# A change to a kernel

A Trainium2 kernel in raw Bass. Each change is traced through the code before it is run; then its result is given, and at the end why.

## The inputs

From the reference program:

~~~python
D_MODEL = 1024
BATCH = 1
SEQ = 512
DEPTH = 1
DEC_BATCH = 8
DEC_SEQ = 1
PAST_LEN = 4096
PAGE_SIZE = 128
N_HEADS_A = 4
DK_A = 128
DV_A = 256
MLSTM_CHUNK = 128
D_B = 1024
N_GROUPS_B = 4
DG_B = D_B // N_GROUPS_B
CHUNK_B = 128
D_FF = 2816
CONV_W = 3
EPS = 1e-6
P_IN = 2 * N_HEADS_A * DK_A + 2 * N_HEADS_A * DV_A + 2 * N_HEADS_A + 2 * D_B + 2 * D_MODEL
kernel_name = "hybrid_mlstm_gmlp_convffn_step"
_drawn_inputs = setup_inputs
def setup_inputs(seed: int = 0) -> dict:
    key = jax.random.key(seed)
    ks = jax.random.split(key, 24)
    nrm = jax.random.normal
    f32 = jnp.float32
    inp = {}
    inp['x_prompt'] = nrm(ks[0], (BATCH, SEQ, D_MODEL), f32)
    inp['x_sample'] = nrm(ks[1], (DEC_BATCH, DEC_SEQ, D_MODEL), f32)
    inp['state_mlstm_C'] = 0.5 * nrm(ks[2], (DEPTH, DEC_BATCH, N_HEADS_A, DV_A, DK_A), f32)
    inp['state_mlstm_n'] = 0.5 * nrm(ks[3], (DEPTH, DEC_BATCH, N_HEADS_A, DK_A), f32)
    inp['state_mlstm_m'] = nrm(ks[4], (DEPTH, DEC_BATCH, N_HEADS_A), f32)
    inp['state_ffn_conv'] = nrm(ks[5], (DEPTH, DEC_BATCH, CONV_W - 1, 2 * D_FF), f32)
    inp['w_in'] = nrm(ks[6], (DEPTH, D_MODEL, P_IN), f32) * D_MODEL ** -0.5
    inp['b_igate'] = -1.0 + 0.1 * nrm(ks[7], (DEPTH, N_HEADS_A), f32)
    inp['b_fgate'] = 3.0 + 0.1 * nrm(ks[8], (DEPTH, N_HEADS_A), f32)
    inp['g_norm1'] = 1.0 + 0.05 * nrm(ks[9], (DEPTH, D_MODEL), f32)
    inp['g_vnorm'] = 1.0 + 0.05 * nrm(ks[10], (DEPTH, D_B), f32)
    inp['w_spatial'] = 0.5 * nrm(ks[11], (DEPTH, N_GROUPS_B, CHUNK_B, CHUNK_B), f32) * CHUNK_B ** -0.5
    inp['b_spatial'] = 1.0 + 0.1 * nrm(ks[12], (DEPTH, N_GROUPS_B, CHUNK_B), f32)
    inp['w_branch_a'] = nrm(ks[13], (DEPTH, N_HEADS_A * DV_A, D_MODEL), f32) * (N_HEADS_A * DV_A) ** -0.5
    inp['w_branch_b'] = nrm(ks[14], (DEPTH, D_B, D_MODEL), f32) * D_B ** -0.5
    inp['w_out'] = nrm(ks[15], (DEPTH, D_MODEL, D_MODEL), f32) * D_MODEL ** -0.5
    inp['g_norm2'] = 1.0 + 0.05 * nrm(ks[16], (DEPTH, D_MODEL), f32)
    inp['w_up'] = nrm(ks[17], (DEPTH, D_MODEL, 2 * D_FF), f32) * D_MODEL ** -0.5
    inp['conv_w'] = nrm(ks[18], (DEPTH, CONV_W, 2 * D_FF), f32) * CONV_W ** -0.5
    inp['conv_b'] = 0.02 * nrm(ks[19], (DEPTH, 2 * D_FF), f32)
    inp['w_down'] = nrm(ks[20], (DEPTH, D_FF, D_MODEL), f32) * D_FF ** -0.5
    inp['g_final'] = 1.0 + 0.05 * nrm(ks[21], (D_MODEL,), f32)
    return inp
def setup_inputs(seed=0):
    import zlib
    import numpy as np
    out = dict(_drawn_inputs(seed))
    spreads = {}
    factors = {'conv_b': 4.364}
    for name, (base, spread) in spreads.items():
        noise = np.random.default_rng([zlib.crc32(name.encode()), seed]).standard_normal(out[name].shape)
        drawn = base * np.exp(spread * noise) if base else spread * noise
        out[name] = __import__('jax').numpy.asarray(drawn.astype(out[name].dtype))
    for name, factor in factors.items():
        out[name] = (out[name] * factor).astype(out[name].dtype)
    return out
~~~

## The kernel

This version passes the check below. Parts that the changes do not touch are left out, as marked.

~~~python
from contextlib import ExitStack
import concourse.bass as bass
from concourse import mybir
F32 = mybir.dt.float32
F32R = mybir.dt.float32r
ALU = mybir.AluOpType
ACT = mybir.ActivationFunctionType
AX_X = mybir.AxisListType.X
P = 128
D_MODEL, SEQ, NB = 1024, 512, 8
NH, DK, DV = 4, 128, 256
NG, D_FF, CONV_W = 4, 2816, 3
# ... lines 13 to 18 stand in the diff
DVA = DV + 1
BIG = -3.0e38
S_GATE = 0
S_VB = S_GATE + 1
S_Q = S_VB + 8
S_U = S_Q + NH
S_K = S_U + 8
S_V = S_K + NH
S_O = S_V + 8
S_BY = S_O + 8
S_AY = S_BY + 16
S_WO = S_AY + 16
S_UP = S_WO + 8
S_DN = S_UP + 2 * FT
DN_CUTS = (0, 8, 15, 22)
N_SLOTS = S_DN + 3 * KT
Y_DVE = 5
B_VB, B_SP, B_K, B_V, B_UNIT = 0, 8, 16, 20, 28
ROWB = 2 * NH * DK
ROW = ROWB + 4 * NH
class At:
    def __init__(self, c, i=None, s=0):
        self.c, self.i, self.s = c, i, s
    def __call__(self, extra=0):
        return self.c + extra if self.i is None else self.i * self.s + (self.c + extra)
    def half(self, extra=0):
        return self.c // 2 + extra if self.i is None else self.i * (self.s // 2) + (self.c // 2 + extra)
    def plus(self, k):
        return At(self.c + k, self.i, self.s)
def hybrid_layer(nc, ins, outs):
    with ExitStack() as ctx:
# ... lines 50 to 53 left out
        def at(name, shape, offset, dt=F32):
            return nc.alloc_sbuf_tensor_at(name, shape, dt, offset=base + offset)
        def sb(name, shape, dt=F32):
            return ctx.enter_context(nc.sbuf_tensor(name, shape, dt))
# ... lines 58 to 77 stand in the diff
        d_arg = at("d_arg", [P, SEQ], 5 * XB + 12288)
        d_exp = at("d_exp", [P, SEQ], 5 * XB + 14336)
        srows = at("srows", [NB, ROW], 4 * XB + 8320)
        tq = [at(f"tq{t}", [P, KT, DK], 4 * XB + 8320 + 4160 * t) for t in range(2)]
        n_s = at("n_s", [NB, NH * DK], 4 * XB + 12480)
        n_t = at("n_t", [NB, NH * DK], 4 * XB + 14528)
        hah = at("hah", [P, KT, TOK], 4 * XB, F32R)
        hal = at("hal", [P, KT, TOK], 5 * XB, F32R)
        so = at("so", [P, KT, TOK], 5 * XB)
# ... lines 87 to 91 left out
        up = [at(f"up{t}", [P, 2 + TOK], F0 + 6688 + 2112 * t) for t in range(2)]
        conv = [at(f"conv{t}", [P, TOK], F0 + 10912 + 2080 * t) for t in range(2)]
        silu = at("silu", [P, TOK], F0 + 15072)
        rbc2 = at("rbc2", [P, TOK], F0 + 17152)
# ... lines 96 to 100 left out
        merged = at("merged", [P, KT, TOK], M0)
        x1 = at("x1", [P, KT, TOK], M0)
        Q0 = 7 * XB
        qT = at("qT", [P, NH, TOK], Q0)
# ... lines 105 to 111 left out
        bcum = at("bcum", [NH, SEQ], G0 + 6240)
        mmax = at("mmax", [NH, SEQ], G0 + 8288)
        g3 = at("g3", [P, SEQ], G0 + 10336)
# ... lines 115 to 121 stand in the diff
        wlo = [at(f"wlo{t}", [P, KT * P], R0 + 16384 + 4096 * t, F32R) for t in range(2)]
# ... lines 123 to 136 left out
        ftmp = [nc.alloc_sbuf_tensor_at(f"ftmp{t}", [P, TOK], F32, offset=ftmp_at + 2080 * t) for t in range(2)]
# ... lines 138 to 185 left out
        nd = sb("nd", [P, 2, 3])
# ... lines 187 to 192 stand in the diff
        s_const = sem("consts_loaded")
# ... lines 194 to 200 left out
        s_xu = sem("x_gain_lo")
        s_r1 = sem("x_scale_ready")
        s_raw = sem("vb_scaled")
# ... lines 204 to 212 left out
        evac = [sem(f"bank_emptied{t}") for t in range(2)]
# ... lines 214 to 232 left out
        s_srow = sem("sample_rows")
# ... lines 234 to 256 left out
        s_m = sem("merged_lo")
# ... lines 258 to 260 left out
        s_x2 = sem("x2_lo")
        s_acc = sem("norm2_sums")
        s_ss2 = sem("norm2_broadcast")
        s_std2 = sem("norm2_std")
        s_ffl = sem("ffn_consts_loaded")
        s_scv = sem("sample_conv_ready")
# ... lines 267 to 272 stand in the diff
        s_al = sem("hidden_lo")
        s_nc = sem("conv_rows_kept")
        s_x2f = sem("result_ready")
# ... lines 276 to 286 left out
        def evacuated(eng, n):
            eng.wait_ge(evac[n.c % 2], n.half(2))
        block = ctx.enter_context(nc.Block())
        @block.sync
        def _(sp):
# ... lines 292 to 338 left out
            for a in range(2):
                h = slice(a * HALF, (a + 1) * HALF)
                for ready_, count, j0, j1 in ((s_y, 2, 0, 2), (s_y, Y_DVE, 2, Y_DVE), (s_yp, KT - Y_DVE, Y_DVE, KT)):
                    sp.wait_ge(ready_, a * (Y_DVE if ready_ is s_y else KT - Y_DVE) + count)
# ... lines 343 to 345 left out
        def _(act):
            def A(out, in_, func=ACT.Copy, **kw_):
                return act.activation(out, in_, func, **kw_)
            def split(n, width=KT * P):
                p = n.c % 2
                act.wait_ge(w_loaded[p], n.half(1) * 16)
                if n.c >= 2:
                    act.wait_ge(done, n())
                A(whi[p][:, 0:width], raw[p][:, 0:width]).then_inc(w_hi, 1)
# ... lines 355 to 357 left out
                act.wait_ge(done, 1)
# ... lines 359 to 367 stand in the diff
            act.dma_start(x0[:, 4:6, :], ins["x_all"][:, 4:6, :]).then_inc(s_x[2], 16)
# ... lines 369 to 372 left out
            for k in range(KT):
# ... lines 374 to 380 left out
                A(xuh[:, k, :], x0[:, k, :], scale=gains[:, 0, k:k + 1]).then_inc(s_xuh, 1)
# ... lines 382 to 384 left out
            A(both(rbc1[:, :]), aux[:, :, 0:HALF], ACT.Sqrt, bias=eps[:, :], scale=1.0 / D_MODEL).then_inc(s_std, 1)
            def normed_hi(k):
                act.wait_ge(s_xr, k + 1)
                A(xh[:, k, :], x0[:, k, :], scale=gains[:, 0, k:k + 1]).then_inc(s_xh, 1)
            def scaled_vb(j):
                act.wait_ge(s_raw, j + 1)
                A(gvs[:, j, :], ftmp[j][:, SEQ:TOK], ACT.Gelu_apprx_tanh)
                act.drain()
                A(ftmp[j][:, :], ftmp[j][:, :], ACT.Gelu_apprx_tanh).then_inc(evac[(S_VB + j) % 2], 1)
# ... lines 394 to 404 left out
            def vb_step(i, t):
                n = At(S_VB + t, i, 2)
                split(n.plus(2))
                apart()
# ... lines 409 to 415 stand in the diff
            A(lfe[:, :], fg[:, :], ACT.Abs, bias=gb[:, 1:2])
            act.drain()
            A(lfe[:, :], lfe[:, :], ACT.Exp, scale=-1.0)
# ... lines 419 to 424 left out
            def q_step(j):
                n = At(S_Q + j)
                if j == 2:
                    act.wait_ge(s_vsr, 1)
# ... lines 429 to 435 stand in the diff
                n = At(S_U + t, i, 2)
                j = i * 2 + t
                split(n.plus(2))
                apart()
                ready(n)
                if first:
                    act.wait_ge(tr_done, B_VB + 7 + t)
# ... lines 443 to 449 stand in the diff
            for t in range(2):
# ... lines 451 to 462 left out
            A(hbh[:, :, SEQ:TOK], us[:, :, :]).then_inc(s_hbh, 1)
            def k_side(h):
                act.wait_ge(s_darg, h + 1)
                A(d_exp[:, :], d_arg[:, :], ACT.Exp).then_inc(s_de, 1)
                for c in range(NC):
                    a = A(wq[:, c * P:(c + 1) * P], aux[:, 1, c * P:(c + 1) * P], ACT.Exp, bias=mpb[:, c, h:h + 1])
                a.then_inc(s_wq, 1)
                A(k_tok[:, :, h, :], trp[h % 2][:, :, :]).then_inc(tre[h % 2], 1)
            for h in range(NH):
# ... lines 472 to 474 left out
                split(n.plus(2))
                ready(n)
                if h < 2:
                    act.wait_ge(s_hbl, 9)
# ... lines 479 to 485 stand in the diff
                act.wait_ge(tr_done, b(1))
                A(v_tok[:, :, i, t * P:(t + 1) * P], trp[t][:, :, :]).then_inc(tre[t], 1)
            def v_step(i, t, first=False):
                n = At(S_V + t, i, 2)
# ... lines 490 to 493 left out
                split(n.plus(2))
                apart()
# ... lines 496 to 502 stand in the diff
            A(srows[:, 0:512], aux[0:NB, 0, :])
# ... lines 504 to 510 left out
            def o_step(i, t):
# ... lines 512 to 516 left out
                for f in range(KT):
                    a = A(kv[:, f, :], rows[t][:, (f // 2) * DK:(f // 2 + 1) * DK], scale=wv[:, b, f:f + 1])
                a.then_inc(s_kv, 1)
# ... lines 520 to 526 stand in the diff
            act.wait_ge(s_p, 1)
            A(hah[:, :, SEQ:TOK], so[:, :, SEQ:TOK]).then_inc(s_hah, 1)
            with act.Fori(0, NC) as c:
                for t in range(4):
# ... lines 531 to 534 left out
                    split(n.plus(2))
                    if t % 2 == 0:
# ... lines 537 to 543 stand in the diff
                        .then_inc(s_hah, 1)
# ... lines 545 to 551 stand in the diff
                A(mh[:, i, :], merged[:, i, :]).then_inc(s_mh, 1)
            with act.Fori(0, KT // 2) as i:
                for t in range(2):
# ... lines 555 to 558 left out
                    A(x2h[:, i * 2 + t, :], x1[:, i * 2 + t, :], scale=gains[:, 2, bass.ds(i * 2 + t, 1)]).then_inc(s_x2h, 1)
            def up_step(i, first=False, last=False):
                for t in range(2):
                    width = (DN_CUTS[t + 1] - DN_CUTS[t]) * P if last else KT * P
                    n = At(S_UP + t, i, 2)
                    if first and t == 0:
                        act.wait_ge(s_ss2, 1)
# ... lines 566 to 578 left out
                A(acth[:, i, :], silu[:, :]).then_inc(s_ah, 1)
# ... lines 580 to 589 left out
            def dn_result(i, t):
                j = i * 2 + t
                apart()
                act.wait_ge(s_x2f, j + 1)
                act.wait_ge(s_accf, j + 1)
                A(sqa[:, :], x1[:, j, :], ACT.Square).then_inc(s_sqf, 1)
# ... lines 596 to 604 left out
            for a in range(2):
                h = slice(a * HALF, (a + 1) * HALF)
                act.wait_ge(s_x2f, KT + a)
                A(sqa[:, h], x1[:, KT - 1, h], ACT.Square).then_inc(s_sqf, 1)
# ... lines 609 to 612 left out
            A(xg[:, KT - 1, :], x1[:, KT - 1, :], scale=gains[:, 3, KT - 1:KT]).then_inc(s_xg, 1)
        @block.vector
        def _(dve):
            TT, TS, STT = dve.tensor_tensor, dve.tensor_scalar, dve.scalar_tensor_tensor
# ... lines 617 to 622 left out
                dve.wait_ge(done, n(2))
# ... lines 624 to 630 stand in the diff
            dve.memset(nd[:, :, :], 0.0).then_inc(evac[1], 1)
# ... lines 632 to 635 left out
            for r in range(KT // 2):
# ... lines 637 to 642 left out
                for k in (2 * r, 2 * r + 1):
                    dve.wait_ge(s_xuh, k + 1)
                    STT(xul[:, k, :], x0[:, k, :], gains[:, 0, k:k + 1], xuh[:, k, :].bitcast(F32),
                        ALU.mult, ALU.subtract).then_inc(s_xu, 1)
            low(At(1))
            dve.wait_ge(s_std, 1)
            dve.reciprocal(rbc1[:, :], rbc1[:, :]).then_inc(s_r1, 1)
# ... lines 650 to 656 stand in the diff
                STT(xl[:, k, :], x0[:, k, :], gains[:, 0, k:k + 1], xh[:, k, :].bitcast(F32),
# ... lines 658 to 664 stand in the diff
            scaled_vb(0)
# ... lines 666 to 691 left out
            def gate_outputs():
# ... lines 693 to 696 left out
                last = mmax[:, :].rearrange("h (c t) -> h c t", c=NC)[:, :, P - 1]
# ... lines 698 to 706 left out
            def vb_side(j):
                dve.wait_ge(tr_done, B_VB + j + 1)
# ... lines 709 to 718 left out
            evacuated(dve, At(S_VB + 7))
# ... lines 720 to 727 stand in the diff
            dve.tensor_copy(rv[:, NC:NC + NB], aux[:, 1, 80:88]).then_inc(s_vsr, 1)
# ... lines 729 to 735 stand in the diff
                cols = bass.ds(i * 2 * P + t * P, P) if not isinstance(i, int) else slice((i * 2 + t) * P, (i * 2 + t + 1) * P)
                for c in range(NC):
                    o = STT(vst[t][:, c, :], g_tok[:, c, cols], rv[:, c:c + 1], gvrow[:, cols], ALU.mult, ALU.mult)
                o.then_inc(s_vst, 1)
            def u_step(i, t, last=False):
# ... lines 741 to 754 left out
                TT(hbl[:, j, 0:SEQ], ftmp[t][:, 0:SEQ], hbh[:, j, 0:SEQ].bitcast(F32), ALU.subtract).then_inc(s_hbl, 1)
# ... lines 756 to 776 left out
            TT(hbl[:, :, SEQ:TOK], us[:, :, :], hbh[:, :, SEQ:TOK].bitcast(F32), ALU.subtract).then_inc(s_hbl, 1)
            def k_side(h):
                dve.wait_ge(tr_done, B_K + h + 1)
                if h == 0:
                    dve.wait_ge(s_gcol, 1)
                for c in range(NC):
                    s = slice(c * P, (c + 1) * P)
                    o = STT(d_arg[:, s], aux[:, 1, s], gcol[:, c, h:h + 1], maskmin[:, :], ALU.add, ALU.min)
                o.then_inc(s_darg, 1)
                dve.wait_ge(s_de, h + 1)
                TT(sd[:, h, :, :].rearrange("p c t -> p (c t)"), aux[:, 0, :], d_exp[:, :], ALU.mult)
                dve.wait_ge(s_wq, h + 1)
                TT(qT[:, h, 0:SEQ], qT[:, h, 0:SEQ], wq[:, :], ALU.mult).then_inc(s_auxu, 1)
            for h in range(NH):
# ... lines 791 to 796 stand in the diff
            TT(R(9), R(1), R(2), ALU.add)
            dve.drain()
            TT(R(3), R(9), R(0), ALU.max)
            dve.drain()
# ... lines 801 to 808 stand in the diff
            TT(n_t[:, :], n_s[:, :], qr, ALU.mult)
            dve.drain()
            dve.tensor_reduce(R(7), h4(n_t[:, :]), AX_X, ALU.add)
            dve.drain()
            TT(n_t[:, :], kr, qr, ALU.mult)
# ... lines 814 to 819 stand in the diff
            TT(R(7), R(7), R(4), ALU.mult)
            dve.drain()
            TT(R(9), R(8), R(7), ALU.add)
# ... lines 823 to 833 left out
            TT(n_s[:, :], n_s[:, :], n_t[:, :], ALU.add)
            dve.tensor_copy(srows[:, 1024:1032].rearrange("p (c h) -> p c h", c=2), srt[:, 4:6, :])
# ... lines 836 to 844 stand in the diff
# ... lines 845 to 868 left out
            TT(so[:, :, SEQ:TOK], so[:, :, SEQ:TOK], hs[:, :, :].rearrange("p b f -> p f b"), ALU.mult).then_inc(s_p, 1)
            dve.wait_ge(s_hah, 1)
            TT(hal[:, :, SEQ:TOK], so[:, :, SEQ:TOK], hah[:, :, SEQ:TOK].bitcast(F32), ALU.subtract).then_inc(s_hal, 1)
            with dve.Fori(0, NC) as c:
                for t in range(4):
# ... lines 874 to 887 left out
                    TT(so[part], so[part], aux[:, 1, 0:DV].rearrange("p (a b) -> p a b", a=2), ALU.mult).then_inc(s_p, 1)
                    if t % 2 == 1:
                        ready(n)
# ... lines 891 to 897 stand in the diff
            with dve.Fori(0, KT) as i:
                n = At(S_AY + 1, i, 2)
# ... lines 900 to 906 stand in the diff
                dve.wait_ge(s_mh, i + 1)
                TT(ml[:, i, :], merged[:, i, :], mh[:, i, :].bitcast(F32), ALU.subtract).then_inc(s_m, 1)
            dve.wait_ge(s_xres, 16)
            with dve.Fori(0, KT // 2) as i:
                for t in range(2):
# ... lines 912 to 918 stand in the diff
                    dve.wait_ge(s_x2h, i * 2 + (t + 1))
                    STT(x2l[:, j, :], x1[:, j, :], gains[:, 2, bass.ds(j, 1)], x2h[:, j, :].bitcast(F32),
                        ALU.mult, ALU.subtract).then_inc(s_x2, 1)
            def hidden_low(i):
                dve.wait_ge(s_ah, i + 1)
                TT(actl[:, i, :], silu[:, :], acth[:, i, :].bitcast(F32), ALU.subtract).then_inc(s_al, 1)
            def up_step(i, first=False, last=False):
                for t in range(2):
                    n = At(S_UP + t, i, 2)
                    f = i * 2 + t
                    if first and t == 0:
# ... lines 930 to 932 left out
                        dve.reciprocal(rbc2[:, :], rbc2[:, :])
                        low(n.plus(2))
                        dve.drain()
# ... lines 936 to 942 stand in the diff
                        hidden_low(i - 1)
                    if not (first and t == 0):
                        low(n.plus(2), (DN_CUTS[t + 1] - DN_CUTS[t]) * P if last else KT * P)
# ... lines 946 to 960 left out
            def dn_tile(i, t, final=False):
                for s in range(1 if final else 3):
                    w = (3 * t + s + 2) % 3
                    low(At(S_DN + 3 * t + s + 2, i, 6), (DN_CUTS[w + 1] - DN_CUTS[w]) * P)
# ... lines 965 to 977 stand in the diff
                TT(acc[:, :], acc[:, :], sqa[:, :], ALU.add).then_inc(s_accf, 1)
# ... lines 979 to 994 left out
        def _(pool):
# ... lines 996 to 1003 left out
            pool.wait_ge(s_xu, KT)
            pool.wait_ge(s_r1, 1)
            for k in range(KT):
                pool.tensor_tensor(x0[:, k, :], x0[:, k, :], rbc1[:, :], ALU.mult).then_inc(s_xr, 1)
# ... lines 1008 to 1015 left out
            def squares(jt, t):
                pool.wait_ge(tre[t], jt.half(2))
# ... lines 1018 to 1033 left out
            pool.tensor_tensor(acct[:, :, :], acct[:, :, :], sqt[:, :, :], ALU.add).then_inc(s_vss, 1)
# ... lines 1035 to 1047 left out
            for b in range(NB):
# ... lines 1049 to 1053 left out
                pair = lambda a: a.rearrange("p (h a) k -> p h a k", h=NH)
                pool.tensor_tensor(pair(tq[b % 2][:, :, :]), pair(c_ring[:, t, :, :]),
                                   rows[t][:, 512:1024].rearrange("p (h k) -> p h k", h=NH).unsqueeze(2)
                                   .broadcast_to([P, NH, 2, DK]), ALU.mult).then_inc(s_tq, 1)
# ... lines 1058 to 1072 left out
            pool.dma_start(xres[:, :, :], ins["x_all"]).then_inc(s_xres, 16)
            pool.wait_ge(s_st, NC * NH + 1)
            pool.dma_start(outs["state"], state[:, :, :]).then_inc(s_out, 16)
            pool.wait_ge(done, S_WO + 1)
# ... lines 1077 to 1086 left out
            pool.tensor_tensor(sconv[:, :, :], sconv[:, :, :], sct[:, :, :], ALU.add).then_inc(s_scv, 1)
# ... lines 1088 to 1095 left out
            pool.nop().then_inc(s_acc, 1)
            with pool.Fori(0, FT) as i:
                for t in range(2):
                    pool.wait_ge(s_up, i * 2 + (t + 1))
                    pool.tensor_copy(nconv[:, i * 2 + t, :], up[t][:, SEQ:2 + TOK]).then_inc(s_nc, 1)
            pool.wait_ge(s_nc, 2 * FT)
# ... lines 1102 to 1111 left out
        @block.tensor
# ... lines 1113 to 1138 stand in the diff
                for c in range(NC):
                    m = pe.transpose(trp[b.c % 2][:, c, :], ftmp[b.c % 2][:, c * P:(c + 1) * P], ident[:, :])
                m.then_inc(tr_done, 1)
            pe.wait_ge(evac[0], 1)
            for k in range(KT):
                pe.wait_ge(s_sq[k % 2], k // 2 + 1)
                for a in range(2):
                    m = MM(aux[:, a, 0:HALF], ones[:, :], sq[k % 2][:, a * HALF:(a + 1) * HALF],
                           start=k == 0, stop=k == KT - 1)
# ... lines 1148 to 1158 stand in the diff
                for t in range(2):
                    vb_tile(i, t)
# ... lines 1161 to 1170 stand in the diff
                pe.wait_ge(tre[t], b.half(1))
                for c in range(NC):
                    m = MM(trp[t][:, c, :], vst[t][:, c, :], ws[:, i, :], start=True, stop=True)
                m.then_inc(tr_done, 1)
            def gate_columns():
# ... lines 1176 to 1178 left out
                MM(aux[:, 1, 0:32], ones[0:NH, :], dm[:, :, :, :].rearrange("k a c h -> k (a c h)"), start=True, stop=True)
                MM(aux[0:NB, 1, 64:68], ig[:, SEQ:TOK], ident[0:NH, 0:NH], start=True, stop=True)
# ... lines 1181 to 1190 stand in the diff
                if h == 0:
                    pe.wait_ge(s_gcol, 1)
                else:
                    pe.wait_ge(s_auxu, h)
                for c in range(NC):
                    s = slice(c * P, (c + 1) * P)
                    MM(aux[:, 0, s], ftmp[h % 2][:, s], qT[:, h, s], start=True, stop=True)
# ... lines 1198 to 1221 stand in the diff
                pe.wait_ge(tre[t % 2], b.half(1))
                pe.wait_ge(s_st, c * 4 + (t + 1))
                num = trp[t % 2][:, :, :].rearrange("p a b -> p (a b)")[:, 0:DVA]
                MM(num, qs[t % 2][:, :], state[:, t, :], start=True, stop=False)
                MM(num, sds[t % 2][:, :], v_tok[:, c, t, :], start=False, stop=True).then_inc(s_num, 1)
                MM(aux[:, 0, 0:DVA], kw[t % 2][:, :], v_tok[:, c, t, :], start=True, stop=True).then_inc(s_unit, 1)
            def unit_transposes(c, t):
                b = At(B_UNIT + t, c, 4)
                pe.wait_ge(tre[t % 2], b.half(2))
                for a in range(2):
                    m = pe.transpose(aux[:, 1, a * P:(a + 1) * P], hn[t % 2][:, a * P:(a + 1) * P], ident[:, :])
                m.then_inc(s_ht, 1)
# ... lines 1234 to 1260 stand in the diff
                    bank = (S_DN + t) % 2
# ... lines 1262 to 1269 stand in the diff
            pe.wait_ge(s_accf, KT)
            for a in range(2):
                MM(aux[:, a, 0:HALF], ones[:, :], acc[:, a * HALF:(a + 1) * HALF], start=True, stop=False)
# ... lines 1273 to 1281 left out
def kernel(**inputs):
# ... lines 1283 to 1290 left out
    q0, k0, v0, o0 = 0, hk, 2 * hk, 2 * hk + hv
# ... lines 1292 to 1333 left out
    back = np.argsort(order)
# ... lines 1335 to 1345 left out
~~~

## The check

Each version is built for the chip and then run in the instruction-level simulator with its race detector on. The run must end, and the outputs must be finite and agree with the reference within bounds. A version can fail by a data race, a semaphore race, a deadlock, NaN or inf, wrong values, a read of memory that it has not written, or a refusal by the build. The simulator fills memory that was never written with NaN and refuses most reads of bytes that still belong to an earlier tile. The race detector takes semaphore waits and drains, with what follows from them, as order. Queue order serves between TensorE's matmuls and transposes, except in the row-tile case below; on another engine it does not order a compute instruction's write after an earlier compute instruction's read, whatever the distance. It also counts as data races, when nothing orders them, two engines on one PSUM bank and 32-partition quadrant, reads included; two matmuls from different row tiles of one tiling mode into one bank and quadrant; and two Pool instructions in which different Q7 cores both read or both write the same 16 partitions, the cores being counted from each operand's start partition. A wait on an engine's compute instruction covers its earlier compute instructions. Most reads of SBUF or PSUM bytes last written under another tensor's name are refused, padding included.

## Change 1, to the kernel above

~~~diff
--- before.py
+++ after.py
@@ -13,6 +13,7 @@
 EPS = 1e-6
 TOK = SEQ + NB
 HALF = TOK // 2
+CUT = 240
 KT = D_MODEL // P
 NC = SEQ // P
 FT = D_FF // P
@@ -58,20 +59,17 @@
         def sem(name):
             return ctx.enter_context(nc.semaphore(name))
         XB = KT * TOK * 4
-        xh = at("xh", [P, KT, TOK], 0, F32R)
-        xl = at("xl", [P, KT, TOK], XB, F32R)
-        x2h = at("x2h", [P, KT, TOK], 0, F32R)
-        x2l = at("x2l", [P, KT, TOK], XB, F32R)
+        def pair(name, offset):
+            t = at(name, [P, 2, KT, TOK], offset, F32R)
+            return t, t[:, 1, :, :], t[:, 0, :, :]
+        x_hl, xh, xl = pair("x_hl", 0)
+        x2_hl, x2h, x2l = pair("x2_hl", 0)
         xg = at("xg", [P, KT, TOK], 0)
         y = at("y", [P, KT, TOK], XB)
-        xuh = at("xuh", [P, KT, TOK], 2 * XB, F32R)
-        xul = at("xul", [P, KT, TOK], 3 * XB, F32R)
+        xu_hl, xuh, xul = pair("xu_hl", 2 * XB)
         rbc1 = at("rbc1", [P, TOK], 5 * XB + 12288)
-        hbh = at("hbh", [P, KT, TOK], 2 * XB, F32R)
-        hbl = at("hbl", [P, KT, TOK], 3 * XB, F32R)
-        mh = at("mh", [P, KT, TOK], 2 * XB, F32R)
-        ml = at("ml", [P, KT, TOK], 3 * XB, F32R)
-        actl = at("actl", [P, FT, TOK], 2 * XB, F32R)
+        hb_hl, hbh, hbl = pair("hb_hl", 2 * XB)
+        m_hl, mh, ml = pair("m_hl", 2 * XB)
         g_tok = at("g_tok", [P, NC, D_MODEL], 4 * XB)
         gvrow = at("gvrow", [P, D_MODEL], 5 * XB)
         nmx = at("nmx", [NH, NH, SEQ], 5 * XB + 4096)
@@ -115,7 +113,8 @@
         lfe = at("lfe", [NH, TOK], G0 + 12384)
         assert Q0 + 41152 <= 165952
         xres = at("xres", [P, KT, TOK], Q0)
-        acth = at("acth", [P, FT, TOK], Q0, F32R)
+        act_hl = at("act_hl", [P, 2, 5 * XB // 4], 2 * XB, F32R)
+        actl, acth = [act_hl[:, a, 0:FT * TOK].rearrange("p (f t) -> p f t", f=FT) for a in range(2)]
         R0 = 165952
         raw = [at(f"raw{t}", [P, KT * P], R0 + 4096 * t) for t in range(2)]
         whi = [at(f"whi{t}", [P, KT * P], R0 + 8192 + 4096 * t, F32R) for t in range(2)]
@@ -187,6 +186,10 @@
         out_ps = [ctx.enter_context(nc.psum_tensor(f"out{t}", [P, 2, 512], F32)) for t in range(2)]
         trp = [ctx.enter_context(nc.psum_tensor(f"trp{t}", [P, NC, P], F32)) for t in range(2)]
         aux = ctx.enter_context(nc.psum_tensor("aux", [P, 2, 512], F32))
+        def tokens(bank):
+            return bank[:, :, :].rearrange("p a b -> p (a b)")[:, 512 - CUT:512 - CUT + TOK]
+        def cross(bank):
+            return bank[:, 0, 512 - 2 * CUT:512 - CUT]
         scratch = nc.dram_tensor("scratch", (NB, ROW), F32).ap()
         s_x = [sem(f"x_loaded{k}") for k in range(KT // 2)]
         s_g = sem("gains_loaded")
@@ -267,6 +270,9 @@
         s_up = sem("up_scaled")
         s_tap = sem("tap2_ready")
         s_cv = sem("conv_ready")
+        s_qc = sem("q_copied")
+        s_kc = sem("k_copied")
+        s_vc = sem("v_copied")
         s_sil = sem("silu_ready")
         s_pr = sem("hidden_product")
         s_ah = sem("hidden_hi")
@@ -359,9 +365,9 @@
             def both(t):
                 return t.rearrange("p (a b) -> p a b", a=2)
             def out2(n):
-                return out_ps[n.c % 2][:, :, 0:HALF]
+                return tokens(out_ps[n.c % 2])
             def smp(n):
-                return out_ps[n.c % 2][:, 1, HALF - NB:HALF]
+                return tokens(out_ps[n.c % 2])[:, SEQ:TOK]
             def table_of_sqrt():
                 A(unused[:, :], eps[:, :], ACT.Sqrt)
             act.dma_start(gains[:, :, :], ins["gains"]).then_inc(s_g, 16)
@@ -409,7 +415,7 @@
                 ready(n)
                 act.wait_ge(tr_done, n(-2))
                 A(gvs[:, i * 2 + t, :], smp(n), ACT.Gelu_apprx_tanh)
-                A(both(ftmp[t][:, :]), out2(n), ACT.Gelu_apprx_tanh).then_inc(evac[n.c % 2], 1)
+                A(ftmp[t][:, :], out2(n), ACT.Gelu_apprx_tanh).then_inc(evac[n.c % 2], 1)
             vb_step(1, 0)
             evacuated(act, At(S_GATE))
             act.wait_ge(s_const, 16)
@@ -429,7 +435,7 @@
                     A(rv[:, :], rv[:, :], ACT.Sqrt, bias=eps[:, :], scale=1.0 / D_MODEL).then_inc(s_rv, 1)
                 split(n.plus(2))
                 ready(n)
-                A(both(qT[:, j, :]), out2(n)).then_inc(evac[n.c % 2], 1)
+                A(qT[:, j, :], out2(n)).then_inc(s_qc, 1)
             for j in range(NH):
                 q_step(j)
             def u_step(i, t, first=False):
@@ -443,7 +449,7 @@
                 else:
                     act.wait_ge(s_hbl, i * 2 + (t - 1))
                 A(us[:, j, :], smp(n), ACT.Gelu_apprx_tanh)
-                A(both(ftmp[t][:, :]), out2(n), ACT.Gelu_apprx_tanh).then_inc(evac[n.c % 2], 1)
+                A(ftmp[t][:, :], out2(n), ACT.Gelu_apprx_tanh).then_inc(evac[n.c % 2], 1)
                 apart()
                 act.wait_ge(s_hbp, i * 2 + (t + 1))
                 A(hbh[:, j, 0:SEQ], ftmp[t][:, 0:SEQ]).then_inc(s_hbh, 1)
@@ -479,7 +485,7 @@
                 else:
                     act.wait_ge(tr_done, B_K + h - 1)
                 A(ks[:, h, :], smp(n), scale=DK ** -0.5)
-                A(both(ftmp[h % 2][:, :]), out2(n), scale=DK ** -0.5).then_inc(evac[n.c % 2], 1)
+                A(ftmp[h % 2][:, :], out2(n), scale=DK ** -0.5).then_inc(s_kc, 1)
             def v_side(i, t):
                 b = At(B_V + t, i, 2)
                 apart()
@@ -496,7 +502,7 @@
                 ready(n)
                 act.wait_ge(tr_done, At(B_V + t, i, 2)(-1))
                 A(vs[:, :, i * 2 + t], smp(n))
-                A(both(ftmp[t][:, :]), out2(n)).then_inc(evac[n.c % 2], 1)
+                A(ftmp[t][:, :], out2(n)).then_inc(s_vc, 1)
             for t in range(2):
                 v_step(0, t, True)
             act.wait_ge(s_rowd, 1)
@@ -520,7 +526,7 @@
                 split(n.plus(2))
                 apart()
                 ready(n)
-                A(both(so[:, b, :]), out2(n), ACT.Sigmoid).then_inc(evac[n.c % 2], 1)
+                A(so[:, b, :], out2(n), ACT.Sigmoid).then_inc(evac[n.c % 2], 1)
             with act.Fori(0, 2) as i:
                 for t in range(4):
                     o_step(i, t)
@@ -537,7 +543,7 @@
                         ready(n)
                         if t == 0:
                             act.wait_ge(s_hal, 1)
-                        A(both(ftmp[t // 2][:, :]), out2(n), ACT.Sigmoid).then_inc(evac[n.c % 2], 1)
+                        A(ftmp[t // 2][:, :], out2(n), ACT.Sigmoid).then_inc(evac[n.c % 2], 1)
                     apart()
                     act.wait_ge(s_p, c * 4 + (t + 2))
                     A(hah[:, 2 * t:2 * t + 2, bass.ds(c * P, P)], so[:, 2 * t:2 * t + 2, bass.ds(c * P, P)])\
@@ -545,7 +551,7 @@
             with act.Fori(0, KT) as i:
                 n = At(S_AY, i, 2)
                 split(n.plus(2))
-                A(both(ftmp[0][:, :]), out2(n), ACT.Sigmoid).then_inc(evac[n.c % 2], 1)
+                A(ftmp[0][:, :], out2(n), ACT.Sigmoid).then_inc(evac[n.c % 2], 1)
                 split(n.plus(3))
                 apart()
                 act.wait_ge(s_ms, i + 1)
@@ -624,7 +630,7 @@
             def both(t):
                 return t.rearrange("p (a b) -> p a b", a=2)
             def out2(n):
-                return out_ps[n.c % 2][:, :, 0:HALF]
+                return tokens(out_ps[n.c % 2])
             dve.memset(eps[:, :], EPS)
             dve.memset(mrun[:, :], 0.0).then_inc(s_init, 1)
             dve.memset(ones[:, :], 1.0).then_inc(evac[0], 1)
@@ -650,7 +656,7 @@
             dve.drain()
             ready(At(S_GATE))
             for at0, rows_ in ((0, ig), (32, fg)):
-                o = TT(both(rows_[:, :]), out_ps[0][at0:at0 + NH, :, 0:HALF], both(rbc1[at0:at0 + NH, :]), ALU.mult)
+                o = TT(rows_[:, :], tokens(out_ps[0])[at0:at0 + NH, :], rbc1[at0:at0 + NH, :], ALU.mult)
             o.then_inc(evac[0], 1)
             def normed_low(k):
                 dve.wait_ge(s_xh, k + 1)
@@ -658,7 +664,7 @@
                     ALU.mult, ALU.subtract).then_inc(s_xn, 1)
             def scaled_vb(j):
                 ready(At(S_VB + j))
-                TT(both(ftmp[j][:, :]), out2(At(S_VB + j)), both(rbc1[:, :]), ALU.mult).then_inc(s_raw, 1)
+                TT(ftmp[j][:, :], out2(At(S_VB + j)), rbc1[:, :], ALU.mult).then_inc(s_raw, 1)
             low(At(2))
             for k in range(4):
                 normed_low(k)
@@ -720,8 +726,13 @@
             TT(ssq[:, :, :], gvs[:, :, :], gvs[:, :, :], ALU.mult)
             dve.drain()
             dve.tensor_reduce(cq[:, :], ssq[:, :, :].rearrange("p f b -> p b f"), AX_X, ALU.add).then_inc(s_ssm, 1)
+            def q_cross(j):
+                dve.wait_ge(s_qc, j + 1)
+                TT(qT[:, j, 0:CUT], cross(out_ps[(S_Q + j) % 2]), qT[:, j, 0:CUT], ALU.add).then_inc(evac[(S_Q + j) % 2], 1)
             low(At(S_Q + 2))
+            q_cross(0)
             low(At(S_Q + 3))
+            q_cross(1)
             dve.wait_ge(s_vss, 1)
             dve.tensor_reduce(rv[:, 0:NC], acct[:, :, :], AX_X, ALU.add)
             dve.wait_ge(s_ssk, 8)
@@ -729,7 +740,9 @@
             dve.wait_ge(s_rv, 1)
             dve.reciprocal(rv[:, :], rv[:, :])
             low(At(S_Q + 4))
+            q_cross(2)
             low(At(S_Q + 5))
+            q_cross(3)
             dve.wait_ge(s_cp, 48)
             dve.drain()
             def v_stage(i, t):
@@ -791,6 +804,9 @@
                 if h >= 1:
                     k_side(h - 1)
                 low(At(S_K + h + 2))
+                dve.wait_ge(s_kc, h + 1)
+                front = ftmp[h % 2][:, 0:CUT]
+                STT(front, cross(out_ps[(S_K + h) % 2]), DK ** -0.5, front, ALU.mult, ALU.add).then_inc(evac[(S_K + h) % 2], 1)
             k_side(NH - 1)
             R = lambda r: srt[:, r, :]
             dve.wait_ge(s_ss, 32)
@@ -801,8 +817,14 @@
             TT(R(4), R(9), R(3), ALU.subtract)
             TT(R(5), R(0), R(3), ALU.subtract)
             TS(R(6), R(3), -1.0, None, ALU.mult).then_inc(s_sg, 1)
+            def v_cross(i, t):
+                front = ftmp[t][:, 0:CUT]
+                dve.wait_ge(s_vc, i * 2 + (t + 1))
+                TT(front, cross(out_ps[(S_V + t) % 2]), front, ALU.add).then_inc(evac[(S_V + t) % 2], 1)
             low(At(S_V + 2))
+            v_cross(0, 0)
             low(At(S_V + 3))
+            v_cross(0, 1)
             dve.wait_ge(s_srow, 1)
             h4 = lambda a: a.rearrange("p (h k) -> p h k", h=NH)
             kr, qr = srows[:, 0:512], srows[:, 512:1024]
@@ -814,6 +836,7 @@
             dve.drain()
             dve.tensor_reduce(R(8), h4(n_t[:, :]), AX_X, ALU.add)
             low(At(S_V + 4))
+            v_cross(1, 0)
             dve.wait_ge(s_sge, 1)
             dve.drain()
             TT(R(8), R(8), R(5), ALU.mult)
@@ -836,9 +859,11 @@
             TT(srows[:, 1032:1036], R(4), R(11), ALU.mult)
             TT(srows[:, 1036:1040], R(8), R(11), ALU.mult).then_inc(s_srd, 1)
             low(At(S_V + 5))
+            v_cross(1, 1)
             with dve.Fori(2, 4) as i:
                 for t in range(2):
                     low(At(S_V + t + 2, i, 2))
+                    v_cross(i, t)
             evacuated(dve, At(S_V + 7))
             evacuated(dve, At(S_V + 6))
             dve.wait_ge(s_scal, 16)
@@ -891,7 +916,7 @@
                         evacuated(dve, n.plus(-1))
                         for r in range(4):
                             dve.wait_ge(s_cs[r], 32)
-                        TT(both(merged[:, c * 2 + t // 2, :]), both(ftmp[t // 2][:, :]), out2(n), ALU.mult)\
+                        TT(merged[:, c * 2 + t // 2, :], ftmp[t // 2][:, :], out2(n), ALU.mult)\
                             .then_inc(evac[n.c % 2], 1)
                     dve.wait_ge(s_hah, c * 4 + (t + 2))
                     TT(hal[part], so[part], hah[part].bitcast(F32), ALU.subtract).then_inc(s_hal, 1)
@@ -900,7 +925,7 @@
                 low(n.plus(1))
                 ready(n)
                 evacuated(dve, n.plus(-1))
-                TT(both(ftmp[0][:, :]), both(ftmp[0][:, :]), out2(n), ALU.mult).then_inc(evac[n.c % 2], 1)
+                TT(ftmp[0][:, :], ftmp[0][:, :], out2(n), ALU.mult).then_inc(evac[n.c % 2], 1)
                 low(n.plus(2))
                 dve.drain()
                 TT(merged[:, i, :], merged[:, i, :], ftmp[0][:, :], ALU.add).then_inc(s_ms, 1)
@@ -912,7 +937,9 @@
                     n = At(S_WO + t, i, 2)
                     j = i * 2 + t
                     ready(n)
-                    TT(both(x1[:, j, :]), out2(n), both(xres[:, j, :]), ALU.add).then_inc(evac[n.c % 2], 1)
+                    TT(x1[:, j, :], out2(n), xres[:, j, :], ALU.add)
+                    dve.drain()
+                    TT(x1[:, j, 0:CUT], cross(out_ps[n.c % 2]), x1[:, j, 0:CUT], ALU.add).then_inc(evac[n.c % 2], 1)
                     dve.drain()
                     dve.nop().then_inc(s_x1, 1)
                     low(n.plus(2))
@@ -936,7 +963,7 @@
                     ready(n)
                     if not first:
                         dve.wait_ge(s_nc, i * 2 + (t - 1))
-                    TT(both(up[t][:, 2:2 + TOK]), out2(n), both(rbc2[:, :]), ALU.mult).then_inc(evac[n.c % 2], 1)
+                    TT(up[t][:, 2:2 + TOK], out2(n), rbc2[:, :], ALU.mult).then_inc(evac[n.c % 2], 1)
                     dve.drain()
                     dve.nop().then_inc(s_up, 1)
                     if t == 0 and not first:
@@ -965,13 +992,19 @@
                 j = i * 2 + t
                 dve.wait_ge(done, At(S_DN + 3 * t + 2, i, 6)(2))
                 bank = (S_DN + t) % 2
-                o = out_ps[bank][:, :, 0:HALF]
+                o = tokens(out_ps[bank])
                 if final:
                     for a in range(2):
                         h = slice(a * HALF, (a + 1) * HALF)
-                        TT(x1[:, j, h], o[:, a, :], x1[:, j, h], ALU.add).then_inc(s_x2f, 1)
+                        m = TT(x1[:, j, h], o[:, h], x1[:, j, h], ALU.add)
+                        if a == 0:
+                            dve.drain()
+                            m = TT(x1[:, j, 0:CUT], cross(out_ps[bank]), x1[:, j, 0:CUT], ALU.add)
+                        m.then_inc(s_x2f, 1)
                     return
-                TT(both(x1[:, j, :]), o, both(x1[:, j, :]), ALU.add).then_inc(evac[bank], 1)
+                TT(x1[:, j, :], o, x1[:, j, :], ALU.add)
+                dve.drain()
+                TT(x1[:, j, 0:CUT], cross(out_ps[bank]), x1[:, j, 0:CUT], ALU.add).then_inc(evac[bank], 1)
                 dve.drain()
                 dve.nop().then_inc(s_x2f, 1)
                 dve.wait_ge(s_sqf, j + 1)
@@ -1113,26 +1146,41 @@
         def _(pe):
             def MM(*a, **k):
                 return pe.matmul(*a, **k)
-            def tile(n, hi, lo, k0=0, nk=KT, bank=None, use=None, start=True, stop=True, mid=None, mid_at=3, each=None, end=None):
+            def tile(n, hl, k0=0, nk=KT, bank=None, use=None, start=True, stop=True, mid=None, mid_at=3, each=None, end=None,
+                     twin=False):
                 p = n.c % 2
                 pe.wait_ge(w_lo, n(1))
                 if start:
                     pe.wait_ge(evac[p if bank is None else bank], n.half(1) if use is None else use)
-                o = out_ps[p if bank is None else bank]
+                b = out_ps[p if bank is None else bank]
+                both_ = b[:, 0, 512 - 2 * CUT:512].rearrange("p (a t) -> p a t", a=2)
+                front, back = b[:, 0, 512 - CUT:512], b[:, 1, 0:TOK - CUT]
                 for k in range(nk):
                     if each is not None:
                         pe.wait_ge(each, k + 1)
                     w = slice(k * P, (k + 1) * P)
-                    for wt, x in ((whi[p], hi), (whi[p], lo), (wlo[p], hi)):
-                        for a in range(2):
-                            m = MM(o[:, a, 0:HALF], wt[:, w], x[:, k0 + k, a * HALF:(a + 1) * HALF],
-                                   start=start and k == 0 and wt is whi[p] and x is hi,
-                                   stop=stop and k == nk - 1 and wt is wlo[p])
+                    first, last = start and k == 0, stop and k == nk - 1
+                    x, hi, lo = hl(k0 + k)
+                    if twin:
+                        MM(both_, whi[p][:, w], x[:, :, 0:CUT], start=first, stop=last, skip_group_check=True)
+                    else:
+                        MM(front, whi[p][:, w], hi[:, 0:CUT], start=first, stop=False)
+                        MM(front, whi[p][:, w], lo[:, 0:CUT], start=False, stop=False)
+                    MM(back, whi[p][:, w], hi[:, CUT:TOK], start=first, stop=False)
+                    MM(back, whi[p][:, w], lo[:, CUT:TOK], start=False, stop=False)
+                    MM(front, wlo[p][:, w], hi[:, 0:CUT], start=False, stop=last, skip_group_check=twin)
+                    m = MM(back, wlo[p][:, w], hi[:, CUT:TOK], start=False, stop=last)
                     if k == mid_at and mid is not None:
                         mid()
                 m.then_inc(done, 1)
                 if end is not None:
                     end()
+            def of(t):
+                return lambda k: (t[:, :, k, :], t[:, 1, k, :], t[:, 0, k, :])
+            def ha_of(k):
+                return None, hah[:, k, :], hal[:, k, :]
+            def act_of(k):
+                return act_hl[:, :, k * TOK:(k + 1) * TOK], acth[:, k, :], actl[:, k, :]
             def transposes(b, evn):
                 evacuated(pe, evn)
                 pe.wait_ge(tre[b.c % 2], b.half(1))
@@ -1148,11 +1196,11 @@
                 m.then_inc(s_ssk if k < KT - 1 else done, 1)
             def vb_tile(i, t, each=None):
                 n = At(S_VB + t, i, 2)
-                tile(n, xh, xl, each=each, mid_at=5, mid=lambda: transposes(At(B_VB + t - 1, i, 2), n.plus(-1)))
-            tile(At(S_GATE), xuh, xul, each=s_xu)
-            tile(At(S_VB), xuh, xul)
+                tile(n, of(x_hl), each=each, mid_at=5, mid=lambda: transposes(At(B_VB + t - 1, i, 2), n.plus(-1)))
+            tile(At(S_GATE), of(xu_hl), each=s_xu)
+            tile(At(S_VB), of(xu_hl))
             pe.wait_ge(s_tri, 1)
-            tile(At(S_VB + 1), xuh, xul, end=lambda: transposes(At(B_VB), At(S_VB)))
+            tile(At(S_VB + 1), of(xu_hl), end=lambda: transposes(At(B_VB), At(S_VB)))
             vb_tile(1, 0, each=s_xn)
             vb_tile(1, 1)
             with pe.Fori(2, 4) as i:
@@ -1161,10 +1209,10 @@
             def v_sums():
                 pe.wait_ge(s_ssm, 1)
                 MM(aux[:, 1, 80:88], ones[:, :], cq[:, :], start=True, stop=True).then_inc(s_ssk, 1)
-            tile(At(S_Q), xh, xl, mid_at=5, mid=lambda: transposes(At(B_VB + 7), At(S_VB + 7)))
-            tile(At(S_Q + 1), xh, xl, mid=v_sums)
+            tile(At(S_Q), of(x_hl), twin=True, mid_at=5, mid=lambda: transposes(At(B_VB + 7), At(S_VB + 7)))
+            tile(At(S_Q + 1), of(x_hl), twin=True, mid=v_sums)
             for j in range(2, NH):
-                tile(At(S_Q + j), xh, xl)
+                tile(At(S_Q + j), of(x_hl), twin=True)
             def spatial(i, t):
                 b = At(B_SP + t, i, 2)
                 pe.wait_ge(s_vst, i * 2 + (t + 1))
@@ -1181,10 +1229,10 @@
                 MM(aux[0:NB, 1, 68:72], lf[:, SEQ:TOK], ident[0:NH, 0:NH], start=True, stop=True).then_inc(s_gcd, 1)
             pe.wait_ge(s_tri, 2)
             for t in range(2):
-                tile(At(S_U + t), xh, xl, end=lambda: spatial(0, t))
+                tile(At(S_U + t), of(x_hl), end=lambda: spatial(0, t))
             with pe.Fori(1, 4) as i:
                 for t in range(2):
-                    tile(At(S_U + t, i, 2), xh, xl, end=lambda: spatial(i, t))
+                    tile(At(S_U + t, i, 2), of(x_hl), end=lambda: spatial(i, t))
             gate_columns()
             def k_side(h):
                 evacuated(pe, At(S_K + h))
@@ -1198,24 +1246,24 @@
                 MM(aux[:, 1, :], ones[0:NH, :], nmx[:, h, :], start=True, stop=True)
                 transposes(At(B_K + h), At(S_K + h))
             for h in range(NH):
-                tile(At(S_K + h), xh, xl, mid=(lambda: k_side(h - 1)) if h >= 1 else None)
+                tile(At(S_K + h), of(x_hl), twin=True, mid_at=5, mid=(lambda: k_side(h - 1)) if h >= 1 else None)
             def sample_rows():
                 pe.wait_ge(s_auxu, NH)
                 for h in range(NH):
                     pe.transpose(aux[0:NB, 0, h * P:(h + 1) * P], ks[:, h, :], ident[:, :])
                     m = pe.transpose(aux[0:NB, 1, h * P:(h + 1) * P], qT[:, h, SEQ:TOK], ident[:, :])
                 m.then_inc(s_rowd, 1)
-            tile(At(S_V), xh, xl, mid=lambda: k_side(NH - 1))
-            tile(At(S_V + 1), xh, xl, mid=lambda: transposes(At(B_V), At(S_V)), end=sample_rows)
+            tile(At(S_V), of(x_hl), twin=True, mid_at=5, mid=lambda: k_side(NH - 1))
+            tile(At(S_V + 1), of(x_hl), twin=True, mid_at=5, mid=lambda: transposes(At(B_V), At(S_V)), end=sample_rows)
             with pe.Fori(1, 4) as i:
                 for t in range(2):
-                    tile(At(S_V + t, i, 2), xh, xl,
+                    tile(At(S_V + t, i, 2), of(x_hl), twin=True, mid_at=5,
                          mid=lambda: transposes(At(B_V + t - 1, i, 2), At(S_V + t - 1, i, 2)))
-            tile(At(S_O), xh, xl, mid=lambda: transposes(At(B_V + 7), At(S_V + 7)))
-            tile(At(S_O + 1), xh, xl)
+            tile(At(S_O), of(x_hl), mid=lambda: transposes(At(B_V + 7), At(S_V + 7)))
+            tile(At(S_O + 1), of(x_hl))
             with pe.Fori(1, 4) as i:
                 for t in range(2):
-                    tile(At(S_O + t, i, 2), xh, xl)
+                    tile(At(S_O + t, i, 2), of(x_hl))
             def unit_products(c, t):
                 b = At(B_UNIT + t, c, 4)
                 pe.wait_ge(s_stg, c * 4 + (t + 1))
@@ -1234,27 +1282,27 @@
             pe.wait_ge(s_hbl, 9)
             with pe.Fori(0, NC) as c:
                 for t in range(4):
-                    xs = (xh, xl) if t % 2 == 0 else (hbh, hbl)
-                    tile(At(S_BY + t, c, 4), *xs, mid_at=1, mid=lambda: unit_products(c, t), end=lambda: unit_transposes(c, t))
+                    xs = of(x_hl) if t % 2 == 0 else of(hb_hl)
+                    tile(At(S_BY + t, c, 4), xs, mid_at=1, mid=lambda: unit_products(c, t), end=lambda: unit_transposes(c, t))
             with pe.Fori(0, KT) as i:
-                tile(At(S_AY, i, 2), xh, xl)
+                tile(At(S_AY, i, 2), of(x_hl))
                 pe.wait_ge(s_hal, NC * NH + 1)
-                tile(At(S_AY + 1, i, 2), hah, hal)
-            tile(At(S_WO), mh, ml, each=s_m)
-            tile(At(S_WO + 1), mh, ml)
+                tile(At(S_AY + 1, i, 2), ha_of)
+            tile(At(S_WO), of(m_hl), twin=True, each=s_m)
+            tile(At(S_WO + 1), of(m_hl), twin=True)
             with pe.Fori(1, 4) as i:
                 for t in range(2):
-                    tile(At(S_WO + t, i, 2), mh, ml)
+                    tile(At(S_WO + t, i, 2), of(m_hl), twin=True)
             def norm_sums(ready, count, signal):
                 pe.wait_ge(ready, count)
                 for a in range(2):
                     m = MM(aux[:, a, 0:HALF], ones[:, :], acc[:, a * HALF:(a + 1) * HALF], start=True, stop=True)
                 m.then_inc(signal, 1)
-            tile(At(S_UP), x2h, x2l, each=s_x2, mid_at=5, mid=lambda: norm_sums(s_acc, 1, s_ss2))
-            tile(At(S_UP + 1), x2h, x2l)
+            tile(At(S_UP), of(x2_hl), each=s_x2, mid_at=5, mid=lambda: norm_sums(s_acc, 1, s_ss2))
+            tile(At(S_UP + 1), of(x2_hl))
             with pe.Fori(1, FT) as i:
                 for t in range(2):
-                    tile(At(S_UP + t, i, 2), x2h, x2l)
+                    tile(At(S_UP + t, i, 2), of(x2_hl))
             def dn_pair(i, first=False):
                 for s in range(6):
                     t, q = s // 3, s % 3
@@ -1262,8 +1310,8 @@
                     n = At(S_DN + s, i, 6)
                     if first and s < 3:
                         pe.wait_ge(s_al, FT - 1 if q < 2 else FT)
-                    tile(n, acth, actl, k0=DN_CUTS[q], nk=DN_CUTS[q + 1] - DN_CUTS[q], bank=bank,
-                         use=At(S_DN + t, i, 2).half(1), start=q == 0, stop=q == 2)
+                    tile(n, act_of, k0=DN_CUTS[q], nk=DN_CUTS[q + 1] - DN_CUTS[q], bank=bank,
+                         use=At(S_DN + t, i, 2).half(1), start=q == 0, stop=q == 2, twin=True)
             dn_pair(0, True)
             with pe.Fori(1, KT // 2) as i:
                 dn_pair(i)
~~~

### Trace

1. Hunks in order.
   - `CUT = 240`. `pair` builds `x_hl`, `x2_hl`, `xu_hl`, `hb_hl` and `m_hl`, with lo in the first half and hi in the second. `act_hl` replaces `actl` and `acth`.
   - `tokens` and `cross` are views of an `out_ps` pair. `s_qc`, `s_kc` and `s_vc` are new semaphores.
   - ACT: flat reads everywhere. The Q, K and V steps increment the new semaphores instead of `evac`.
   - DVE: `q_cross`, the K front add and `v_cross` now increment `evac`. WO and DN get a drain and a cross add. The gate, vb, up, BY and AY reads are flat.
   - PE: `tile` takes `hl` and `twin`. K and V use `mid_at=5`.

2. PSUM columns. `tokens` is flat 272..791: bank 0 columns 272..511 (240) and bank 1 columns 0..279 (280). `cross` is bank 0 columns 32..271. `both_` is columns 32..511 as 2 x 240. Its a=0 half receives `x[:, 0]` = lo and its a=1 half receives hi. So cross = whi·lo and front = whi·hi, then `MM(front, wlo...)` adds wlo·hi. The back gets all three products in bank 1. Matmul widths are 480, 240 and 280, each inside one bank. Sample tokens 512..519 are bank 1 columns 272..279, beyond the cut. The sum per token is the same three products as before.

3. Does a start flag wipe a partial sum? In the Trainium skill's PSUM page, `first_mm` clears bits over the whole 2 KiB bank, and a matmul without it adds where the bit is set. In twin form only `both_` at k=0 starts bank 0, and it writes both column groups. Front with wlo then has start=False on set bits. `back` starts bank 1 separately. Without twin, front starts bank 0 and back starts bank 1. In DN with q=1 or q=2, `first` is False throughout, so all 22 k values accumulate. `mid` writes only `trp` and `aux`. The twin calls in bank 0 carry `skip_group_check`, which covers `both_` stopping before the final front matmul.

4. Addresses. XB = 16640. `act_hl` halves are 20800 elements = 83200 B, so half 1 starts at 33280 + 83200 = 116480 = 7·XB = Q0, the former `acth` offset. FT·TOK = 11440 elements = 45760 B, so the used ranges are 33280..79040 and 116480..162240, the old ones. The nominal end is 199680, past R0 = 165952. Are weights touched? No access goes beyond 11440 of a half, so no. 199680 is under the roughly 208 KiB usable, though the base is in left-out lines. The step of 20800 elements fits a 16-bit field, as does 4160 for the pairs.

5. Swapped halves: does another tensor lose its ordering? `xg` at 0 now lies over `x2l`, and `y` over `x2h`. `xg` follows DN results, whose `done` covers every PE read of x2. `x2h` is written after WO results, past the last x read in AY. `mh` follows `s_ms`, past the BY reads of hb. `hbh` follows the xu tiles. `hah` and `hal` are separate at 4·XB and 5·XB. Reads stay under the writing name: DVE reads views of the same tensor.

6. Q phase. S_Q = 9, with evac parities 1,0,1,0. ACT writes `qT[:, j]` and increments `s_qc` to j+1. DVE waits j+1, adds the cross and increments evac once. `q_cross(0)` comes after `low(S_Q+2)`, and tile S_Q+2 needs that evac, so it is available. `q_cross(1)` precedes the `s_ssk` wait, whose sum lies in tile S_Q+1. ACT at j=2 waits `s_vsr`, which DVE gives before it waits `s_rv`. Then `low(S_Q+4)` and `q_cross(2)` follow. No circle. The later DVE use `TT(qT...wq)` is past `dve.drain()`. PE reads `qT` after `evacuated(S_K+h)`, a later DVE increment.

7. K phase, h=0. `low(S_K+2)` waits for tile S_K; `s_kc` 1; front add; evac. At h=1, PE in tile S_K+1 calls `k_side(0)`, whose evacuated(S_K) is met. DVE `k_side(0)` then finds `tr_done` 17. At h=3, `k_side(2)` runs inside tile S_K+3 and needs S_K+2 emptied, from the end of DVE trip 2. Afterwards DVE `k_side(3)` needs the mid of tile S_V. That tile needs w_lo from trip 2 and the bank of S_K+2, both available. ACT overwrites `ftmp[h%2]` after `tr_done` B_K+h-1, behind the transpose of h-2, which itself waited for the front add. The scale DK**-0.5 is applied to the cross in the STT too, one PSUM and one SBUF tensor.

8. V phase. S_V = 25. Tile S_V+1 has at k=5 `transposes(B_V, S_V)`, needing `v_cross(0,0)`. DVE reaches it after `low(S_V+2)`, which waits only for tile S_V. `v_cross(0,1)` stands before the `s_srow` wait, and tile S_V+2 needs it. `v_cross(1,0)` stands before `s_sge`. `v_cross(1,1)` is behind `s_sge`: can ACT be waiting for it first? The ACT lines giving `s_sge` are left out. The old DVE order, with `low(S_V+5)` behind `s_sge`, already forbids that signal from following the whole V loop; `s_sg` is given before all V crosses. Last trip i=3, t=1: `s_vc` reaches 8, low(S_O+1), evac; S_V+7 is then counted once.

9. Semaphore race: evac is raised by ACT and DVE at different phases. Increment n+2 follows tile n+2, which waited for increment n, so they are chained. `s_qc`, `s_kc` and `s_vc` each have one producer.

10. Bank sharing. The DVE cross read follows the ACT read through the new semaphores, and the ACT sample reads precede the signalled copy. PE re-enters only after evac, which sits on the last DVE read.

11. WO and DN. The first TT writes `x1`, a drain follows, the cross TT rewrites 0:240, and a drain precedes the nop. The final tile's a=0 covers 0..259 and holds the cross range. Counts are 7 + 1 and 7 + 2, matching ACT's KT + a. `bank` matches the tile's bank. `hl(k0+k)` keeps the DN offset, and the waits of 21 and 22 on `s_al` cover k < 15 and k < 22.

12. Flat operands: `up[2:522]`, `rbc2`, `merged`, `so` and the gate rows at partitions 0 and 32 are all 520 wide on both sides.

13. Forecast: no fault is found. The riskiest new access is the DVE update of `ftmp` and `qT` between the ACT copy and the PE reads, closed by `dve.wait_ge(s_kc, h + 1)` and its siblings with evac moved to the add. A small doubt remains over the oversized `act_hl` and left-out aliases.

Verdict before the run: it passes the check (chance of passing: 85 in 100).

### Result

The version passed the check. It also gave the right result on a Trainium2 chip.

## Why change 1 passed

A near version read memory that it had not written, or went out of bounds:

~~~text
RuntimeError: Attempt to read data for sbuf tensor act_hl_99 (id: 57) accessed memory that's potentially conflicting with
  - actl_57 (line 56, 
~~~

From that version to this one:

~~~diff
--- before.py
+++ after.py
@@ -71,5 +71,4 @@
         hb_hl, hbh, hbl = pair("hb_hl", 2 * XB)
         m_hl, mh, ml = pair("m_hl", 2 * XB)
-        actl = at("actl", [P, FT, TOK], 2 * XB, F32R)
         g_tok = at("g_tok", [P, NC, D_MODEL], 4 * XB)
         gvrow = at("gvrow", [P, D_MODEL], 5 * XB)
@@ -115,6 +114,6 @@
         assert Q0 + 41152 <= 165952
         xres = at("xres", [P, KT, TOK], Q0)
-        acth = at("acth", [P, FT, TOK], Q0, F32R)
         act_hl = at("act_hl", [P, 2, 5 * XB // 4], 2 * XB, F32R)
+        actl, acth = [act_hl[:, a, 0:FT * TOK].rearrange("p (f t) -> p f t", f=FT) for a in range(2)]
         R0 = 165952
         raw = [at(f"raw{t}", [P, KT * P], R0 + 4096 * t) for t in range(2)]
~~~

The place most likely to break is the double-width operand of the down projection. `act_of` gives `act_hl[:, :, k * TOK:(k + 1) * TOK]`, and with `twin=True` one matmul reads `x[:, :, 0:CUT]`, both halves at once. The DVE writes `actl` and ACT writes `acth`. In the near version these were separate `at(...)` tensors over the same bytes: `actl` at 2·XB = 33280 and `acth` at Q0 = 116480. The address arithmetic was already right, since a half is 20800 elements, or 83200 B, and 33280 + 83200 = 116480.

The run still stopped at the read of `act_hl`, naming `actl` as the conflicting tensor. The rule comes from the check's text and the message: most reads of bytes last written under another tensor's name are refused, this matmul's read of `act_hl` among them. The passing version keeps it with `actl, acth = [act_hl[:, a, 0:FT * TOK].rearrange(...) for a in range(2)]`, so both writers and the matmul use one tensor. The slice stops at 11440 elements per half, so weights at R0 = 165952 are never reached although `act_hl` nominally ends at 199680.

The sums also hold. `both_` puts whi·lo in the cross columns and whi·hi in the front, and the DVE adds `cross` before it raises `evac`.

The trace in hindsight. The forecast was right. Steps 4 and 5 reach the place where the near version failed: step 4 gives the halves at 33280 and 116480, and step 5 says "Reads stay under the writing name". Step 5 treats that in one sentence and does not name `act_hl`, the tensor in the message; step 13 leaves it as a doubt. The pass settles that doubt for the simulator, and the correct chip result agrees with the addresses and the sums. Step 8 rested on left-out ACT lines for `s_sge` and argued from the old DVE order; the pass shows no deadlock there. The base offset in step 4 also lies in left-out lines, and the build accepted it.

To carry over. When one matmul operand is widened to span two buffers that were separate tensors, check that every writer is a view of the very tensor that is read, besides checking that the half stride lands on the old addresses.
